# A change to a kernel

A Trainium2 kernel in raw Bass. Each change is traced through the code before it is run; then its result is given, and at the end why.

## The inputs

From the reference program:

~~~python
D_MODEL = 1024
BATCH = 1
SEQ = 256
DEPTH = 1
DEC_BATCH = 1
DEC_SEQ = 64
PAST_LEN = 128
CHUNK = 64
LEFT_CHUNKS = 8
ATT_WINDOW = LEFT_CHUNKS * CHUNK
BAND = ATT_WINDOW + CHUNK
N_HEADS = 16
HEAD_DIM = 64
D_ATT = N_HEADS * HEAD_DIM
MAX_REL = 128
N_REL = 2 * MAX_REL + 1
D_CONV = D_MODEL
CONV_WIDTH = 31
N_EXPERTS = 32
TOP_K = 4
D_EXPERT = D_MODEL
SWIGLU_LIMIT = 7.0
SWIGLU_ALPHA = 1.702
MOE_BLOCK = 128
LN_EPS = 1e-5
NEG_INF = -1e30
DN_ALPHA = (2 * DEPTH) ** 0.25
DN_BETA = (8 * DEPTH) ** -0.25
C_IN = 3 * D_ATT + 2 * D_CONV + 2 * D_MODEL
SPLITS = (D_ATT, 2 * D_ATT, 3 * D_ATT, 3 * D_ATT + D_CONV, 3 * D_ATT + 2 * D_CONV,
          3 * D_ATT + 2 * D_CONV + D_MODEL)
kernel_name = 'streaming_band_attn_conformer_conv_moe'
~~~

The reference program's inputs, by name, type and shape:

~~~text
x_prompt: float32 [1, 256, 1024]
x_sample: float32 [1, 64, 1024]
cache_k: float32 [1, 1, 128, 16, 64]
cache_v: float32 [1, 1, 128, 16, 64]
state_conv: float32 [1, 1, 30, 1024]
w_in: float32 [1, 1024, 7168]
b_in: float32 [1, 7168]
rel_bias: float32 [1, 16, 257]
w_att_o: float32 [1, 1024, 1024]
w_dw: float32 [1, 31, 1024]
b_dw: float32 [1, 1024]
conv_ln_g: float32 [1, 1024]
conv_ln_b: float32 [1, 1024]
w_pw: float32 [1, 1024, 1024]
w_out: float32 [1, 1024, 1024]
b_out: float32 [1, 1024]
ln1_g: float32 [1, 1024]
ln1_b: float32 [1, 1024]
w_router: float32 [1, 1024, 32]
b_router: float32 [1, 32]
w_gate: float32 [1, 32, 1024, 1024]
b_gate: float32 [1, 32, 1024]
w_up: float32 [1, 32, 1024, 1024]
b_up: float32 [1, 32, 1024]
w_down: float32 [1, 32, 1024, 1024]
b_down: float32 [1, 32, 1024]
ln2_g: float32 [1, 1024]
ln2_b: float32 [1, 1024]
~~~

## The kernel

This version passes the check below. Parts that the changes do not touch are left out, as marked.

~~~python
from contextlib import ExitStack
import concourse.bass as bass
from concourse import mybir
ALU = mybir.AluOpType
ACT = mybir.ActivationFunctionType
AXX = mybir.AxisListType.X
F32 = mybir.dt.float32
BF16 = mybir.dt.bfloat16
F16 = mybir.dt.float16
I32 = mybir.dt.int32
U32 = mybir.dt.uint32
P = 128
D = 1024
KC = D // P
NP_, NS_ = 256, 64
T = NP_ + NS_
TT = [(0, 128), (128, 128), (256, 64)]
H, HD = 16, 64
PAIRS = H // 2
PAST = 128
KW = 31
HALO = KW - 1
UEXT = 384
US = HALO + NP_ + HALO
CONVN = NP_ + HALO + NS_
E = 32
TOPK = 4
SLOTS = 32
Q = P // SLOTS
MAXB = T // SLOTS
MAXREL = 128
NREL = 2 * MAXREL + 1
REV = 384
ALPHA = 2.0 ** 0.25
EPS = 1e-5
LIMIT = 7.0
SW_ALPHA = 1.702
SCALE = HD ** -0.5
NEG = -1e30
def encoder_step(nc, x_prompt, x_sample, cache_k, cache_v, state_conv, w_in, b_in, rel_bias, w_att_o,
# ... lines 41 to 43 left out
    rev_dram = nc.dram_tensor("rev_bias", [H, REV], F32, kind="Internal").ap()
    def rows(ap):
        return ap[0].rearrange("(c p) n -> p c n", p=P)
    w_in_v = rows(w_in).rearrange("p c (b s n) -> p c b s n", s=2, n=512)
    w_pw_v, w_att_v, w_out_v = (rows(w).rearrange("p c (s n) -> p c s n", s=2) for w in (w_pw, w_att_o, w_out))
    wg_v, wu_v = (w[0].rearrange("e (p c) n -> e p c n", p=P) for w in (w_gate, w_up))
    wd_v = w_down[0].rearrange("e (q p j) n -> e p q (j n)", q=Q, j=2)
# ... lines 51 to 57 left out
    with ctx:
        WB = KC * D
        S0 = 6 * WB
        SB = ctx.enter_context(nc.sbuf_tensor("SB", [P, S0 + 7902], F32))
        PS = ctx.enter_context(nc.psum_tensor("PS", [P, 8, 512], F32))
        def view(off, *dims, rows=P):
            n = 1
            for d in dims:
                n *= d
            ap = SB[0:rows, off:off + n]
            if len(dims) == 2:
                ap = ap.rearrange("p (a b) -> p a b", a=dims[0])
            if len(dims) == 3:
                ap = ap.rearrange("p (a b c) -> p a b c", a=dims[0], b=dims[1])
            return ap
        def view16(off, dt, *dims, rows=P):
            n = 1
            for d in dims:
                n *= d
            ap = SB[0:rows, off:off + (n + 1) // 2].bitcast(dt)
            if len(dims) == 2:
                ap = ap.rearrange("p (a b) -> p a b", a=dims[0])
            if len(dims) == 3:
                ap = ap.rearrange("p (a b c) -> p a b c", a=dims[0], b=dims[1])
            return ap
        wbuf = [view(i * WB, KC, D) for i in range(6)]
        WG, WU, WD = (wbuf[2], wbuf[0]), (wbuf[1], wbuf[5]), (wbuf[4], wbuf[3])
        ring = [view(s * 4096, KC, 512) for s in range(2)]
        qT = view(WB, KC, T)
        kT = view(WB + 5120, KC, T)
# ... lines 88 to 127 left out
        M0 = S0 + 5120
        tin = view(M0, 256)
        xg = view(M0 + 256, 2, Q, SLOTS)
        hT = view(M0 + 512, 2, Q, SLOTS)
        ysb = view(M0 + 768, 256)
        scat = view(M0 + 1024, T)
        bias_hm = view16(M0 + 1344, BF16, 2, 2, 256)
        bias_lo = view16(M0 + 2522, BF16, 2, 256)
# ... lines 136 to 139 left out
        rankT = view16(M0 + 2208, F16, T, rows=E)
# ... lines 141 to 145 left out
        hot = view16(M0 + 2464, BF16, 2)
        hot16 = view16(M0 + 2465, F16, 2, rows=E)
        slotno = view(M0 + 2778, 1)
        slotcol = view(M0 + 2466, MAXB)
# ... lines 150 to 192 left out
        def sem(name):
            if name not in sems:
                sems[name] = ctx.enter_context(nc.semaphore(name))
            return sems[name]
        def apart(eng):
            eng.wait_ge(sem("tables_done"), 1)
        def load_halves(eng, buf, src, name, used=None, count=None):
            step = src.shape[1] // 2
            for h in range(2):
                if used is not None:
                    eng.wait_ge(sem(used[h]), count)
                eng.dma_start(buf[:, 4 * h:4 * h + 4, :], src[:, step * h:step * h + step, :]).then_inc(sem(f"{name}_{h}"), 16)
        def weights(v, e):
            return v[bass.ds(e, 1)].rearrange("a p c n -> p (a c) n")
        def by_chunk(row):
            return row.rearrange("p (q c) -> p q c", c=KC)
        def x_part(tt, half):
            if tt < 2:
                return xs[:, D * tt + 512 * half:D * tt + 512 * half + 512]
            return xs[64 * half:64 * half + 64, 2 * D:2 * D + 512]
        block = ctx.enter_context(nc.Block())
        @block.sync
        def _(sp):
            for tt in range(2):
                sp.dma_start(xtok[:, tt, :], x_prompt[0, P * tt:P * tt + P, :]).then_inc(sem(f"x{tt}_in"), 16)
            sp.dma_start(xtok[0:NS_, 2, :], x_sample[0]).then_inc(sem("x2_in"), 16)
            for s in range(2):
                sp.dma_start(ring[s], w_in_v[:, :, 3, s, :]).then_inc(sem(f"ring{s}"), 16)
            sp.dma_start(ck_tok, ck_v).then_inc(sem("ck_in"), 16)
            sp.dma_start(cv_tok, cv_v).then_inc(sem("cv_in"), 16)
            sp.dma_start(bv_bc, b_in[:, 2 * D:3 * D].broadcast_to([P, D])).then_inc(sem("bv_in"), 16)
            sp.dma_start(bout_bc, b_out.broadcast_to([P, D])).then_inc(sem("bout_in"), 16)
            for k in range(Q):
                r, c = slice(32 * k, 32 * k + 32), slice(256 * k, 256 * k + 256)
                two = slice(512 * (k // 2), 512 * (k // 2) + 512)
                for which, b in enumerate((b_gate, b_up)):
                    sp.dma_start(raw_hm[r, which, :], b[0, :, two]).then_inc(sem("bias_in"), 16)
                    sp.dma_start(raw_lo[r, which, :], b[0, :, c]).then_inc(sem("bias_in"), 16)
                sp.dma_start(ysb[r, :], b_down[0, :, c]).then_inc(sem("bdown_in"), 16)
            def group(s, src, user, count):
                sp.wait_ge(sem(user), count)
                sp.dma_start(ring[s], src).then_inc(sem(f"ring{s}"), 16)
            with sp.Fori(1, 4) as i:
                for s in range(2):
# ... lines 237 to 240 left out
            for s in range(2):
                group(s, w_in_v[:, :, 2, s, :], "proj_mm", 44 + 4 * s)
            sp.dma_start(nks_v[0:PAST - NS_], ck_v[NS_:PAST]).then_inc(sem("kv_out"), 16)
            sp.dma_start(nvs_v[0:PAST - NS_], cv_v[NS_:PAST]).then_inc(sem("kv_out"), 16)
            sp.wait_ge(sem("convout_ready"), 4)
            sp.dma_start(new_conv_p[0, 0], convout[:, 0, :]).then_inc(sem("conv_out"), 16)
            sp.dma_start(new_conv_s[0, 0], convout[:, 1, :]).then_inc(sem("conv_out"), 16)
            def bias_rows(k):
                return bass.AP(tensor=rev_dram.tensor, offset=k * (H // 2) * REV, ap=[[1, P], [REV, H // 2], [1, 2 * P]])
# ... lines 250 to 256 left out
            sp.dma_start(nvp_v, vtok[:, 0:2, :]).then_inc(sem("v_out"), 16)
            sp.dma_start(nvs_v[PAST - NS_:PAST], vtok[0:NS_, 2, :]).then_inc(sem("v_out"), 16)
            for s in range(2):
                group(s, w_att_v[:, :, s, :], "pw_mm", 4 * (s + 1))
            sp.wait_ge(sem("p_mm"), PAIRS)
            load_halves(sp, WG[0], wg_v[0], "wg0")
            sp.wait_ge(sem("o_mm"), PAIRS)
            sp.wait_ge(sem("bias_ready"), 1)
            sp.dma_start(ln1g_bc, ln1_g.broadcast_to([P, D])).then_inc(sem("ln1_in"), 16)
            sp.dma_start(ln1b_bc, ln1_b.broadcast_to([P, D])).then_inc(sem("ln1_in"), 16)
            sp.dma_start(wr, w_router[0].rearrange("(p c) n -> p c n", p=P)).then_inc(sem("wr_in"), 16)
            sp.dma_start(br_bc, b_router.broadcast_to([P, E])).then_inc(sem("wr_in"), 16)
            for s in range(2):
                group(s, w_out_v[:, :, s, :], "ao_mm", 4 * (s + 1))
            sp.wait_ge(sem("ktok_ready"), 6)
            sp.dma_start(nkp_v, ktok[:, 0:2, :]).then_inc(sem("k_out"), 16)
            sp.dma_start(nks_v[PAST - NS_:PAST], ktok[0:NS_, 2, :]).then_inc(sem("k_out"), 16)
            sp.wait_ge(sem("ktok_mm"), 6)
            load_halves(sp, WU[0], wu_v[0], "wu0")
            sp.wait_ge(sem("mix_ready"), KC)
            load_halves(sp, WD[0], wd_v[0], "wd0")
            sp.wait_ge(sem("out_mm"), 3)
            load_halves(sp, WG[1], wg_v[1], "wg1")
            sp.wait_ge(sem("k_out"), 32)
            load_halves(sp, WU[1], wu_v[1], "wu1")
            sp.wait_ge(sem("v_out"), 32)
            sp.wait_ge(sem("logit_mm"), 2)
            load_halves(sp, WD[1], wd_v[1], "wd1")
            sp.wait_ge(sem("tables_done"), 1)
            with sp.Fori(1, E // 2) as q:
                for par in range(2):
                    used = sp.value_load(tbl[0:1, bass.ds(q * 2 + (par - 1), 1)], min_val=1, max_val=200)
                    e = sp.value_load(order[0:1, bass.ds(q * 2 + par, 1)], min_val=0, max_val=E - 1)
                    load_halves(sp, WG[par], weights(wg_v, e), f"wg{par}", ["gate_half", "gate_done"], used)
                    load_halves(sp, WU[par], weights(wu_v, e), f"wu{par}", ["up_half", "up_done"], used)
                    load_halves(sp, WD[par], weights(wd_v, e), f"wd{par}", ["down_half", "down_done"], used)
            used = sp.value_load(tbl[0:1, E - 1:E], min_val=1, max_val=200)
            sp.wait_ge(sem("gate_done"), used)
            sp.dma_start(WG[0][:, 0, :], ln2_g.broadcast_to([P, D])).then_inc(sem("ln2_in"), 16)
            sp.dma_start(WG[0][:, 1, :], ln2_b.broadcast_to([P, D])).then_inc(sem("ln2_in"), 16)
            for tt in range(2):
                sp.wait_ge(sem("y_ready"), tt + 1)
                sp.dma_start(y_prompt[0, P * tt:P * tt + P, :], WG[0][:, 2 + tt, :]).then_inc(sem("y_out"), 16)
            sp.wait_ge(sem("y_ready"), 3)
            sp.dma_start(y_sample[0], WG[0][0:NS_, 4, :]).then_inc(sem("y_out"), 16)
            sp.wait_ge(sem("y_out"), 48)
            sp.wait_ge(sem("kv_out"), 32)
            sp.wait_ge(sem("conv_out"), 32)
        @block.gpsimd
        def _(pool):
            n = [0]
            def link(ins):
                n[0] += 1
                ins.then_inc(sem("pool_chain"), 1)
                pool.wait_ge(sem("pool_chain"), n[0])
# ... lines 312 to 321 left out
            pool.iota(iota, [[1, E]], base=0, channel_multiplier=0,
                      allow_small_or_imprecise_dtypes=True).then_inc(sem("iota_ready"), 1)
            pool.iota(slotbase, [[SLOTS, MAXB]], base=0, channel_multiplier=0,
                      allow_small_or_imprecise_dtypes=True).then_inc(sem("iota_ready"), 1)
            pool.wait_ge(sem("ident_ready"), 1)
            pool.wait_ge(sem("iota_ready"), 2)
# ... lines 328 to 333 left out
            for tt, (_, r) in enumerate(TT):
                link(pool.tensor_scalar(xtok[0:r, tt, :], xtok[0:r, tt, :], ALPHA, None, ALU.mult))
                pool.tensor_tensor(xtok[0:r, tt, :], xtok[0:r, tt, :], bout_bc[0:r], ALU.add).then_inc(sem("xr_ready"), 1)
                pool.wait_ge(sem("xr_ready"), tt + 1)
            pool.wait_ge(sem("bias_in"), 256)
# ... lines 339 to 343 left out
            for part in range(2):
                link(pool.tensor_copy(bias_lo, raw_lo))
                link(pool.tensor_tensor(raw_lo, raw_lo, bias_lo, ALU.subtract))
            pool.tensor_copy(bias_lo, raw_lo).then_inc(sem("bias_ready"), 1)
            pool.wait_ge(sem("bias_ready"), 1)
            link(pool.memset(tri, 1.0))
# ... lines 350 to 377 left out
                    pool.wait_ge(sem("bc_mm"), i + 1)
                    pool.wait_ge(sem("tables_done"), 1)
                    pool.tensor_copy(hot[:, 0:1], onehot[:, bass.ds(e, 1)]).then_inc(sem("hot_ready"), 1)
                    pool.tensor_copy(hot16[:, 0:1], onehot[0:E, bass.ds(e, 1)]).then_inc(sem("hot_ready"), 1)
# ... lines 382 to 386 left out
        def _(act):
# ... lines 388 to 396 left out
            def tile(i, s, t, dst, func, col):
                act.wait_ge(sem("proj_mm"), i * 8 + (s * 4 + t + 1))
                c = s * 4 + t
                act.activation(dst[:, bass.ds(c, 1), :].rearrange("p a n -> p (a n)"), PS[:, t, 0:T], func,
                               bias=parT[:, bass.ds(col + c, 1)]).then_inc(sem("proj_evac"), 1)
# ... lines 402 to 431 left out
            for c in range(KC):
                act.activation(zc[:, c, :], zc[:, c, :], ACT.Silu, bias=parT[:, 72 + c:73 + c],
                               scale=parT[:, 64 + c:65 + c]).then_inc(sem("z_ready"), 1)
            def exps(j):
                pr = probs[j % 2]
                act.wait_ge(sem("scores_ready"), j + 1)
                k = 6 * (j % 2)
                for a, (o, w) in enumerate([(0, 256), (256, 256), (512, 128), (640, 128), (768, 192)]):
                    ins = act.activation(pr[:, o:o + w], pr[:, o:o + w], ACT.Exp, bias=nmax[:, k + a:k + a + 1],
                                         accum_out=psumr[:, k + a:k + a + 1])
                ins.then_inc(sem("exp_done"), 1)
            def evac_p(j):
                pt = pT[j % 2]
                act.wait_ge(sem("p_mm"), j + 1)
                if j == 0:
                    act.wait_ge(sem("conv_out"), 32)
                act.copy(pt[:, 0:512], PS[:, 3, :])
                act.copy(pt[:, 512:896], PS[:, 4, 0:384])
                act.copy(pt[0:64, 896:1024], PS[0:64, 4, 384:512]).then_inc(sem("pT_ready"), 1)
            def evac_o(j):
                act.wait_ge(sem("o_mm"), j + 1)
                act.copy(oT[:, j, :], PS[:, 5, 0:T]).then_inc(sem("o_ready"), 1)
            exps(0)
            for j in range(PAIRS + 1):
# ... lines 456 to 460 left out
            for b in range(6):
                tt, half = b // 2, b % 2
                r = TT[tt][1]
                act.wait_ge(sem("ktok_mm"), b + 1)
                act.copy(ktok[0:r, tt, half * 512:half * 512 + 512], PS[0:r, 4 + b % 4, :]).then_inc(sem("ktok_ready"), 1)
            def std1(tt):
                r = TT[tt][1]
                act.wait_ge(sem("var1"), tt + 1)
                act.activation(rstd[0:r, tt:tt + 1], mv[0:r, tt, 1:2], ACT.Sqrt, bias=eps_c[0:r]).then_inc(sem("std1"), 1)
            def turned_x1(tt):
                act.wait_ge(sem("x1T_mm"), tt + 1)
                act.copy(x1T[:, :, P * tt:P * tt + P], PS[:, 2 * tt:2 * tt + 2, :].rearrange("p b (c n) -> p (b c) n", c=4))\
                   .then_inc(sem("x1T_a"), 1)
            act.wait_ge(sem("xr_ready"), 3)
            act.copy(xtok[64:128, 2, 512:D], xtok[0:64, 2, 512:D]).then_inc(sem("xr2_ready"), 1)
            std1(0)
            act.wait_ge(sem("v_out"), 32)
# ... lines 478 to 485 left out
            act.wait_ge(sem("rankT_mm"), 1)
            act.copy(rankT, PS[0:E, 5, 0:T]).then_inc(sem("rankT_ready"), 1)
            def gathered():
                act.copy(tin, PS[:, 2, 0:256]).then_inc(sem("tin_x"), 1)
            def turned():
                act.copy(xg, PS[:, 3, 256:512].rearrange("p (j q s) -> p j q s", j=2, q=Q)).then_inc(sem("xg_ready"), 1)
            act.wait_ge(sem("gath_mm"), 2)
            gathered()
            act.wait_ge(sem("trx_mm"), 1)
            turned()
            act.wait_ge(sem("tables_done"), 1)
            total = act.value_load(tbl[0:1, E:E + 1], min_val=1, max_val=200)
            with act.Fori(0, total) as i:
                act.wait_ge(sem("gmin"), i + 1)
                act.wait_ge(sem("trx_mm"), i + 1)
                act.activation(tin, PS[:, 0, 0:256], ACT.Sigmoid, scale=SW_ALPHA).then_inc(sem("sig"), 1)
                act.wait_ge(sem("trh_mm"), i + 1)
                act.copy(hT, PS[:, 3, 0:256].rearrange("p (j q s) -> p j q s", j=2, q=Q)).then_inc(sem("hT_ready"), 1)
                act.wait_ge(sem("gath_mm"), i + 3)
                gathered()
                act.wait_ge(sem("trx_mm"), i + 2)
                turned()
                act.wait_ge(sem("down_done"), i + 1)
                act.copy(ysb, PS[:, 2, 256:512]).then_inc(sem("y_sb"), 1)
            for tt, (_, r) in enumerate(TT):
                if tt == 1:
# ... lines 512 to 519 left out
                act.activation(WG[0][0:r, 2 + tt, :], src, ACT.Identity,
                               bias=shift[0:r, tt:tt + 1], scale=rstd[0:r, tt:tt + 1]).then_inc(sem("norm2"), 1)
        @block.vector
        def _(dve):
            n = [0]
            def link(ins):
                n[0] += 1
                ins.then_inc(sem("dve_chain"), 1)
                dve.wait_ge(sem("dve_chain"), n[0])
# ... lines 529 to 544 left out
            for c in range(KC):
                dve.wait_ge(sem("proj_evac"), 4 + 8 + c + 1)
                dve.tensor_tensor(uext[:, c, HALO:HALO + NP_], ua[:, c, 0:NP_], ub[:, c, 0:NP_], ALU.mult).then_inc(sem("u_ready"), 1)
                dve.tensor_tensor(uext[:, c, US:US + NS_], ua[:, c, NP_:T], ub[:, c, NP_:T], ALU.mult).then_inc(sem("u_ready"), 1)
            dve.wait_ge(sem("iota_ready"), 2)
            dve.wait_ge(sem("onehot_ready"), Q)
# ... lines 551 to 556 left out
            for c in range(KC):
                dve.tensor_scalar(yc[:, c, :], uext[:, c, 0:CONVN], dwT[:, c, 0:1], parT[:, 56 + c:57 + c],
                                  ALU.mult, ALU.add).then_inc(sem("conv"), 1)
            with dve.Fori(1, KW) as k:
                for c in range(KC):
# ... lines 562 to 568 left out
            def over_chunks(ap, n):
                return ap.rearrange("p (a n) -> p a n", a=1).broadcast_to([P, KC, n])
# ... lines 571 to 575 left out
            def values(s, tt):
                dve.wait_ge(sem("v_mm"), [(0, 0), (0, 1), (0, 2), (1, 0), (1, 1)].index((s, tt)) + 1)
                for s in range(2) if tt == 2 else [s]:
                    c = slice(512 * s, 512 * s + 512)
                    r = slice(0, P) if tt < 2 else slice(64 * s, 64 * s + 64)
                    dve.tensor_tensor(vtok[0:TT[tt][1], tt, c], PS[r, 2 * s + tt if tt < 2 else 6, :], bv_bc[r, c], ALU.add)\
                       .then_inc(sem("v_ready"), 1)
# ... lines 583 to 592 left out
            def bias_cols(ap, b0, w):
                top = 2 * P - 1 - b0
                return ap[:, :, top:top - w:-1] if top >= w else ap[:, :, top::-1]
# ... lines 596 to 617 left out
            def normalise(j):
                pr = probs[j % 2]
                k = 6 * (j % 2)
                dve.wait_ge(sem("exp_done"), j + 1)
                link(dve.reciprocal(rsum[:, k:k + 5], psumr[:, k:k + 5]))
                for a, (o, n, w) in enumerate([(0, 2, 256), (512, 2, 128), (768, 1, 192)]):
                    v = pr[:, o:o + n * w].rearrange("p (h k) -> p h k", h=n)
                    ins = dve.tensor_tensor(v, v, rsum[:, k + 2 * a:k + 2 * a + n].rearrange("p (h a) -> p h a", a=1)
                                            .broadcast_to([P, n, w]), ALU.mult)
                ins.then_inc(sem("probs_ready"), 1)
# ... lines 628 to 680 left out
            def largest(tiles, bank):
                n = tiles.stop - tiles.start
                link(dve.tensor_tensor(lg[:, tiles, :], PS[:, bank, 0:n * E].rearrange("p (t e) -> p t e", t=n),
                                       br_bc.rearrange("p (a e) -> p a e", a=1).broadcast_to([P, n, E]), ALU.add))
                for tt in range(tiles.start, tiles.stop):
                    ins = dve.max(top8[:, tt, :], lg[:, tt, :])
                link(ins)
                dve.tensor_scalar(ntop[:, tiles], top8[:, tiles, 0], -1.0, None, ALU.mult).then_inc(sem("top_ready"), 1)
# ... lines 689 to 695 left out
                def by_expert(v):
                    return v.rearrange("p (k a) -> p k a", a=1).broadcast_to([P, n * TOPK, E])
# ... lines 698 to 731 left out
            link(dve.tensor_tensor(rank, PS[:, 7, 0:3 * E].rearrange("p (t e) -> p t e", t=3), chosen, ALU.mult))
            dve.tensor_scalar(rank, rank, -1.0, None, ALU.add).then_inc(sem("rank_ready"), 1)
            total_row = PS[0:E, 7, 3 * E:4 * E]
            dve.scalar_tensor_tensor(key, total_row, 64.0, tie, ALU.mult, ALU.subtract)
# ... lines 736 to 740 left out
            link(dve.tensor_reduce(above, key, AXX, ALU.add))
            dve.tensor_scalar(at_place, above_at, above, None, ALU.is_equal).then_inc(sem("at_place_ready"), 1)
            dve.wait_ge(sem("gT_mm"), 1)
            dve.tensor_copy(scat, PS[:, 4, 0:T]).then_inc(sem("scat_ready"), 1)
            dve.wait_ge(sem("order_mm"), 1)
            dve.tensor_copy(order, PS[0:1, 6, E:2 * E])
# ... lines 747 to 768 left out
            link(ins)
            def add_tile(i, tt):
                dve.wait_ge(sem("comb_mm"), i * 3 + (tt + 1))
                if tt < 2:
                    y = yacc[:, D * tt:D * tt + D].rearrange("p (q n) -> p q n", q=Q)
                    ps = PS[:, 4:8, 0:256]
                else:
                    y = yacc[:, 2 * D:2 * D + 512].rearrange("p (b n) -> p b n", b=2)
                    ps = PS[:, 4:6, 0:256]
                dve.scalar_tensor_tensor(y, ps, gcol[:, tt:tt + 1], y, ALU.mult, ALU.add).then_inc(sem("yadd"), 1)
            with dve.Fori(0, E) as k:
                first = dve.value_load(tbl[0:1, bass.ds(k, 1)], min_val=0, max_val=200)
                blocks = dve.value_load(nblk[0:1, bass.ds(k, 1)], min_val=1, max_val=MAXB)
                e = dve.value_load(order[0:1, bass.ds(k, 1)], min_val=0, max_val=E - 1)
                with dve.Fori(0, blocks) as b:
                    i = first + b
                    dve.wait_ge(sem("gate_done"), i + 1)
                    dve.tensor_scalar(PS[:, 0, 0:256], PS[:, 0, 0:256], LIMIT, None, ALU.min).then_inc(sem("gmin"), 1)
                    dve.wait_ge(sem("sig"), i + 1)
                    dve.tensor_tensor(tin, tin, PS[:, 0, 0:256], ALU.mult).then_inc(sem("gsig"), 1)
                    add_tile(i, 0)
                    dve.wait_ge(sem("up_done"), i + 1)
                    dve.tensor_scalar(PS[:, 1, 0:256], PS[:, 1, 0:256], LIMIT, -LIMIT, ALU.min, ALU.max).then_inc(sem("upc"), 1)
                    dve.wait_ge(sem("gsig"), i + 2)
                    dve.wait_ge(sem("upc"), i + 1)
                    dve.scalar_tensor_tensor(tin, PS[:, 1, 0:256], 1.0, tin, ALU.add, ALU.mult).then_inc(sem("h_ready"), 1)
                    add_tile(i, 1)
                    add_tile(i, 2)
                    dve.wait_ge(sem("yadd"), i * 3 + 6)
                    dve.wait_ge(sem("tables_done"), 1)
                    dve.tensor_copy(gcol.rearrange("p (t a) -> p t a", a=1), gates[:, :, bass.ds(e, 1)]).then_inc(sem("gcol_set"), 1)
                    dve.wait_ge(sem("bc_mm"), i + 2)
                    dve.wait_ge(sem("tables_done"), 1)
                    dve.tensor_scalar(scat[:, 0:256], PS[:, 0, 256:512], slotcol[:, bass.ds(b, 1)], None, ALU.is_equal)
                    dve.tensor_scalar(scat[:, 256:T], PS[:, 1, 256:256 + NS_], slotcol[:, bass.ds(b, 1)], None, ALU.is_equal)\
                       .then_inc(sem("scat_ready"), 1)
                    dve.wait_ge(sem("gcol_set"), i + 1)
            total = dve.value_load(tbl[0:1, E:E + 1], min_val=1, max_val=200)
            def var2(tt, src):
                r = TT[tt][1]
                for s in range(2):
                    ins = dve.bn_stats(stats[0:r, tt, 6 * s:6 * s + 6], src[0:r, 512 * s:512 * s + 512])
                link(ins)
                dve.bn_aggr(mv[0:r, tt, :], stats[0:r, tt, :]).then_inc(sem("var2"), 1)
            def shift2(tt):
                r = TT[tt][1]
                dve.wait_ge(sem("var2"), tt + 1)
                dve.wait_ge(sem("std2"), tt + 1)
                link(dve.reciprocal(rstd[0:r, tt:tt + 1], rstd[0:r, tt:tt + 1]))
                dve.scalar_tensor_tensor(shift[0:r, tt:tt + 1], mv[0:r, tt, 0:1], -1.0, rstd[0:r, tt:tt + 1],
                                         ALU.mult, ALU.mult).then_inc(sem("shift2"), 1)
            def affine2(tt):
                r = TT[tt][1]
                v = WG[0][0:r, 2 + tt, :]
                dve.wait_ge(sem("norm2"), tt + 1)
                link(dve.tensor_tensor(v, v, WG[0][0:r, 0, :], ALU.mult))
                dve.tensor_tensor(v, v, WG[0][0:r, 1, :], ALU.add).then_inc(sem("y_ready"), 1)
            add_tile(total, 0)
            dve.wait_ge(sem("yadd"), total * 3 + 4)
# ... lines 828 to 842 left out
        def _(pe):
            def tr(out, in_):
                k = in_.shape[0]
                return pe.transpose(out, in_, ident[0:k, 0:k])
# ... lines 847 to 854 left out
            pe.wait_ge(sem("xT_ready"), 5)
            tr(PS[:, 4, 0:80], par_rows).then_inc(sem("par_mm"), 1)
            pe.wait_ge(sem("xT_ready"), KC)
            def channels(s, wait_bank):
                for t in range(4):
                    wait_bank(t)
                    for c in range(KC):
                        ins = pe.matmul(PS[:, t, 0:T], ring[s][:, c, P * t:P * t + P], xT[:, c, :],
                                        start=(c == 0), stop=(c == KC - 1))
                    ins.then_inc(sem("proj_mm"), 1)
            def proj(i):
                for s in range(2):
                    pe.wait_ge(sem(f"ring{s}"), i * 16 + 16)
                    channels(s, lambda t: pe.wait_ge(sem("proj_evac"), i * 8 + (4 * s + t + 1)))
# ... lines 869 to 897 left out
            def values(s, tt):
                t0, r = TT[tt]
                for c in range(KC):
                    if tt < 2:
                        ins = pe.matmul(PS[:, 2 * s + tt, :], xT[:, c, t0:t0 + r], ring[s][:, c, :],
                                        start=(c == 0), stop=(c == KC - 1))
                    else:
                        for s in range(2):
                            ins = pe.matmul(PS[64 * s:64 * s + 64, 6, :], xT[:, c, t0:t0 + r], ring[s][:, c, :],
                                            start=(c == 0), stop=(c == KC - 1))
                ins.then_inc(sem("v_mm"), 1)
# ... lines 909 to 933 left out
            def pointwise(j, part):
                s, t = j // 4, j % 4
                if part == 0:
                    if t == 0:
                        pe.wait_ge(sem(f"ring{s}"), 16 * 8)
                    if j >= 2:
                        pe.wait_ge(sem("pw_evac"), j - 1)
                for c in range(4 * part, 4 * part + 4):
                    ins = pe.matmul(PS[:, 6 + j % 2, 0:T], ring[s][:, c, P * t:P * t + P], zc[:, c, :],
                                    start=(c == 0), stop=(c == KC - 1))
                if part == 1:
                    ins.then_inc(sem("pw_mm"), 1)
            def transpose_probs(j):
                pr = probs[j % 2]
                pe.wait_ge(sem("probs_ready"), j + 1)
                if j >= 1:
                    pe.wait_ge(sem("pT_ready"), j)
                for h in range(2):
                    for kt in range(2):
                        tr(PS[:, 3, (2 * h + kt) * P:(2 * h + kt) * P + P], pr[:, 256 * h + P * kt:256 * h + P * kt + P])
                    tr(PS[:, 4, P * h:P * h + P], pr[:, 512 + P * h:512 + P * h + P])
                tr(PS[:, 4, 256:384], pr[:, 768:896])
                tr(PS[0:64, 4, 384:512], pr[:, 896:960]).then_inc(sem("p_mm"), 1)
# ... lines 957 to 1022 left out
            def turn_x1(tt):
                r = TT[tt][1]
                pe.wait_ge(sem("x1_ready"), tt + 1)
                for c in range(KC):
                    src = x_part(tt, c // 4)[:, P * (c % 4):P * (c % 4) + P]
                    o = 64 * (c // 4) if tt == 2 else 0
                    out = PS[:, 2 * tt + c // 4, P * (c % 4):P * (c % 4) + P] if tt < 2 else PS[:, 4 + 3 * (c // 4), 64 * (c % 4):64 * (c % 4) + 64]
                    ins = pe.transpose(out, src, ident[o:o + r, o:o + r])
                ins.then_inc(sem("x1T_mm"), 1)
            def logits(tt):
                t0, r = TT[tt]
                for c in range(KC):
                    for o in range(0, P, r):
                        ins = pe.matmul(PS[o:o + r, 5 + tt // 2, E * (tt % 2):E * (tt % 2) + E], x1T[:, c, t0:t0 + r], wr[:, c, :],
                                        start=(c == 0), stop=(c == KC - 1))
                return ins
# ... lines 1039 to 1050 left out
            def ranked(out, tt):
                m = TT[tt][1]
                for s in range(tt + 1):
                    r = TT[s][1]
                    for o in range(0, P, m):
                        w = ones16[0:r, 0:m] if s < tt else tri[0:r, 0:m]
                        ins = pe.matmul(out[o:o + m], w, chosen[0:r, s, :], start=(s == 0), stop=(s == tt))
                return ins
# ... lines 1059 to 1077 left out
            def gather(sel):
                for tt in range(3):
                    for q in range(Q):
                        k = slice(256 * (q % 2), 256 * (q % 2) + 256)
                        r = slice(0, P) if tt < 2 else slice(64 * (q // 2), 64 * (q // 2) + 64)
                        ins = pe.matmul(PS[32 * q:32 * q + 32, 2, 0:256], sel[r, tt, :], x_part(tt, q // 2)[:, k],
                                        start=(tt == 0), stop=(tt == 2))
                ins.then_inc(sem("gath_mm"), 1)
            def turn_x(need):
                pe.wait_ge(sem("tin_x"), need)
                for j in range(2):
                    ins = tr(PS[:, 3, 256 + P * j:256 + P * j + P], tin[:, P * j:P * j + P])
                ins.then_inc(sem("trx_mm"), 1)
            def gate_or_up(bank, buf, loaded, count, which, half, done, hot_count=None):
                for c in range(KC):
                    if c % 4 == 0:
                        pe.wait_ge(sem(f"{loaded}_{c // 4}"), count)
                    if c == 4 and hot_count is not None:
                        pe.wait_ge(sem("hot_ready"), hot_count)
                    for q in range(Q):
                        ins = pe.matmul(PS[32 * q:32 * q + 32, bank, 0:256], xg[:, c % 2, c // 2, :],
                                        buf[:, c, 256 * q:256 * q + 256], start=(c == 0), stop=False)
                    if c == KC // 2 - 1:
                        ins.then_inc(sem(half), 1)
                for q in range(Q):
                    r = slice(64 * (q // 2), 64 * (q // 2) + 64)
                    pe.matmul(PS[32 * q:32 * q + 32, bank, 0:256], hot[r, 0:1].broadcast_to([64, SLOTS]), bias_hm[r, which, q % 2, :],
                              start=False, stop=False)
                for q in range(Q):
                    r = slice(32 * q, 32 * q + 32)
                    ins = pe.matmul(PS[r, bank, 0:256], hot[r, 0:1].broadcast_to([32, SLOTS]), bias_lo[r, which, :],
                                    start=False, stop=True)
                ins.then_inc(sem(done), 1)
            def combine(i, tt):
                pe.wait_ge(sem("yadd"), i * 3 + (3 + tt))
                for q in range(Q):
                    r = slice(32 * q, 32 * q + 32)
                    if tt < 2:
                        out = PS[:, 4 + q, 0:256]
                    else:
                        out = PS[64 * (q // 2):64 * (q // 2) + 64, 4 + q % 2, 0:256]
                    ins = pe.matmul(out, scat[r, TT[tt][0]:sum(TT[tt])], ysb[r, :], start=True, stop=True)
                ins.then_inc(sem("comb_mm"), 1)
# ... lines 1121 to 1127 left out
            with pe.Fori(0, E // 2) as q:
                three = pe.value_load(tbl3[0:1, bass.ds(q, 1)], min_val=0, max_val=200 * 65793)
                starts = [three & 255, (three >> 8) & 255, three >> 16]
                for par in range(2):
                    with pe.Fori(starts[par], starts[par + 1]) as i:
                        pe.wait_ge(sem("xg_ready"), i + 1)
                        pe.wait_ge(sem("gsig"), i + 1)
                        pe.wait_ge(sem("scat_ready"), i + 1)
                        gate_or_up(0, WG[par], f"wg{par}", q * 16 + 16, 0, "gate_half", "gate_done", i * 2 + 2)
                        pe.wait_ge(sem("y_sb"), i + 1)
                        combine(i, 0)
                        pe.wait_ge(sem("h_ready"), i + 1)
                        gate_or_up(1, WU[par], f"wu{par}", q * 16 + 16, 1, "up_half", "up_done")
                        combine(i, 1)
                        pe.wait_ge(sem("sel_ready"), i + 3)
                        pe.wait_ge(sem("tin_x"), i + 1)
                        gather(sel)
                        pe.wait_ge(sem("hT_ready"), i + 1)
                        pe.wait_ge(sem("h_ready"), i + 2)
                        for j in range(2):
                            ins = tr(PS[:, 3, P * j:P * j + P], tin[:, j:256:2])
                        ins.then_inc(sem("trh_mm"), 1)
                        who = hot16[:, 0:1].broadcast_to([E, P])
                        pe.matmul(PS[:, 0, 256:512], who, rankT[:, 0:256], start=True, stop=True)
                        pe.matmul(PS[:, 1, 256:256 + NS_], who, rankT[:, 256:T], start=True, stop=True).then_inc(sem("bc_mm"), 1)
                        combine(i, 2)
                        turn_x(i + 2)
                        pe.wait_ge(sem("hT_ready"), i + 2)
                        for ck in range(KC):
                            if ck % 4 == 0:
                                pe.wait_ge(sem(f"wd{par}_{ck // 4}"), q * 16 + 16)
                            for n in range(Q):
                                ins = pe.matmul(PS[32 * n:32 * n + 32, 2, 256:512], hT[:, ck % 2, ck // 2, :],
                                                WD[par][:, ck, 256 * n:256 * n + 256], start=(ck == 0), stop=(ck == KC - 1))
                            if ck == KC // 2 - 1:
                                ins.then_inc(sem("down_half"), 1)
                        ins.then_inc(sem("down_done"), 1)
            total = pe.value_load(tbl[0:1, E:E + 1], min_val=1, max_val=200)
            pe.wait_ge(sem("y_sb"), total + 1)
            pe.wait_ge(sem("scat_ready"), total + 1)
            for tt in range(3):
                combine(total, tt)
_INS = ["x_prompt", "x_sample", "cache_k", "cache_v", "state_conv", "w_in", "b_in", "rel_bias", "w_att_o",
        "w_dw", "b_dw", "conv_ln_g", "conv_ln_b", "w_pw", "w_out", "b_out", "ln1_g", "ln1_b", "w_router",
        "b_router", "w_gate", "b_gate", "w_up", "b_up", "w_down", "b_down", "ln2_g", "ln2_b"]
_OUTS = [(1, 256, 1024), (1, 64, 1024), (1, 1, 256, 16, 64), (1, 1, 256, 16, 64), (1, 1, 30, 1024),
         (1, 1, 128, 16, 64), (1, 1, 128, 16, 64), (1, 1, 30, 1024)]
def kernel(**inputs):
# ... lines 1176 to 1182 left out
    for name in _INS:
        a = _np.ascontiguousarray(inputs[name])
        arrays[f"in_{name}_dram"] = a
        args.append(nc.dram_tensor(f"in_{name}_dram", a.shape, _mybir.dt.from_np(a.dtype), kind="ExternalInput").ap())
    for i, shape in enumerate(_OUTS):
        args.append(nc.dram_tensor(f"out_{i}_dram", shape, _mybir.dt.float32, kind="ExternalOutput").ap())
# ... lines 1189 to 1192 left out
~~~

## The check

Each version is built for the chip and then run in the instruction-level simulator with its race detector on. The run must end, and the outputs must be finite and agree with the reference within bounds. A version can fail by a data race, a semaphore race, a deadlock, NaN or inf, wrong values, a read of memory that it has not written, or a refusal by the build. The simulator fills memory that was never written with NaN and refuses most reads of bytes that still belong to an earlier tile.

## Change 1, to the kernel above

~~~diff
--- before.py
+++ after.py
@@ -81,7 +81,9 @@
                 ap = ap.rearrange("p (a b c) -> p a b c", a=dims[0], b=dims[1])
             return ap
         wbuf = [view(i * WB, KC, D) for i in range(6)]
-        WG, WU, WD = (wbuf[2], wbuf[0]), (wbuf[1], wbuf[5]), (wbuf[4], wbuf[3])
+        WG, WU, WD = (wbuf[1], wbuf[0]), (wbuf[2], wbuf[3]), (wbuf[4], wbuf[5])
+        every = SB[:, 0:6 * WB].rearrange("p (m c n) -> p m c n", m=6, c=KC)
+        WGU = every[:, 1:3], every[:, 0:4:3]
         ring = [view(s * 4096, KC, 512) for s in range(2)]
         qT = view(WB, KC, T)
         kT = view(WB + 5120, KC, T)
@@ -129,6 +131,7 @@
         tin = view(M0, 256)
         xg = view(M0 + 256, 2, Q, SLOTS)
         hT = view(M0 + 512, 2, Q, SLOTS)
+        sg = view(M0 + 512, 256)
         ysb = view(M0 + 768, 256)
         scat = view(M0 + 1024, T)
         bias_hm = view16(M0 + 1344, BF16, 2, 2, 256)
@@ -196,12 +199,9 @@
             return sems[name]
         def apart(eng):
             eng.wait_ge(sem("tables_done"), 1)
-        def load_halves(eng, buf, src, name, used=None, count=None):
+        def load_half(eng, h, buf, src, name):
             step = src.shape[1] // 2
-            for h in range(2):
-                if used is not None:
-                    eng.wait_ge(sem(used[h]), count)
-                eng.dma_start(buf[:, 4 * h:4 * h + 4, :], src[:, step * h:step * h + step, :]).then_inc(sem(f"{name}_{h}"), 16)
+            eng.dma_start(buf[:, 4 * h:4 * h + 4, :], src[:, step * h:step * h + step, :]).then_inc(sem(f"{name}_{h}"), 16)
         def weights(v, e):
             return v[bass.ds(e, 1)].rearrange("a p c n -> p (a c) n")
         def by_chunk(row):
@@ -259,7 +259,8 @@
             for s in range(2):
                 group(s, w_att_v[:, :, s, :], "pw_mm", 4 * (s + 1))
             sp.wait_ge(sem("p_mm"), PAIRS)
-            load_halves(sp, WG[0], wg_v[0], "wg0")
+            for h in range(2):
+                load_half(sp, h, WU[0], wu_v[0], "wu0")
             sp.wait_ge(sem("o_mm"), PAIRS)
             sp.wait_ge(sem("bias_ready"), 1)
             sp.dma_start(ln1g_bc, ln1_g.broadcast_to([P, D])).then_inc(sem("ln1_in"), 16)
@@ -272,26 +273,35 @@
             sp.dma_start(nkp_v, ktok[:, 0:2, :]).then_inc(sem("k_out"), 16)
             sp.dma_start(nks_v[PAST - NS_:PAST], ktok[0:NS_, 2, :]).then_inc(sem("k_out"), 16)
             sp.wait_ge(sem("ktok_mm"), 6)
-            load_halves(sp, WU[0], wu_v[0], "wu0")
+            for h in range(2):
+                load_half(sp, h, WG[0], wg_v[0], "wg0")
             sp.wait_ge(sem("mix_ready"), KC)
-            load_halves(sp, WD[0], wd_v[0], "wd0")
+            for h in range(2):
+                load_half(sp, h, WD[0], wd_v[0], "wd0")
             sp.wait_ge(sem("out_mm"), 3)
-            load_halves(sp, WG[1], wg_v[1], "wg1")
+            for h in range(2):
+                load_half(sp, h, WG[1], wg_v[1], "wg1")
             sp.wait_ge(sem("k_out"), 32)
-            load_halves(sp, WU[1], wu_v[1], "wu1")
+            for h in range(2):
+                load_half(sp, h, WD[1], wd_v[1], "wd1")
             sp.wait_ge(sem("v_out"), 32)
             sp.wait_ge(sem("logit_mm"), 2)
-            load_halves(sp, WD[1], wd_v[1], "wd1")
+            for h in range(2):
+                load_half(sp, h, WU[1], wu_v[1], "wu1")
             sp.wait_ge(sem("tables_done"), 1)
             with sp.Fori(1, E // 2) as q:
                 for par in range(2):
                     used = sp.value_load(tbl[0:1, bass.ds(q * 2 + (par - 1), 1)], min_val=1, max_val=200)
                     e = sp.value_load(order[0:1, bass.ds(q * 2 + par, 1)], min_val=0, max_val=E - 1)
-                    load_halves(sp, WG[par], weights(wg_v, e), f"wg{par}", ["gate_half", "gate_done"], used)
-                    load_halves(sp, WU[par], weights(wu_v, e), f"wu{par}", ["up_half", "up_done"], used)
-                    load_halves(sp, WD[par], weights(wd_v, e), f"wd{par}", ["down_half", "down_done"], used)
+                    for h, read in enumerate(("gu_half", "gu_read")):
+                        sp.wait_ge(sem(read), used)
+                        load_half(sp, h, WG[par], weights(wg_v, e), f"wg{par}")
+                        load_half(sp, h, WU[par], weights(wu_v, e), f"wu{par}")
+                    for h, read in enumerate(("down_half", "down_done")):
+                        sp.wait_ge(sem(read), used)
+                        load_half(sp, h, WD[par], weights(wd_v, e), f"wd{par}")
             used = sp.value_load(tbl[0:1, E - 1:E], min_val=1, max_val=200)
-            sp.wait_ge(sem("gate_done"), used)
+            sp.wait_ge(sem("gu_read"), used)
             sp.dma_start(WG[0][:, 0, :], ln2_g.broadcast_to([P, D])).then_inc(sem("ln2_in"), 16)
             sp.dma_start(WG[0][:, 1, :], ln2_b.broadcast_to([P, D])).then_inc(sem("ln2_in"), 16)
             for tt in range(2):
@@ -488,7 +498,7 @@
             def gathered():
                 act.copy(tin, PS[:, 2, 0:256]).then_inc(sem("tin_x"), 1)
             def turned():
-                act.copy(xg, PS[:, 3, 256:512].rearrange("p (j q s) -> p j q s", j=2, q=Q)).then_inc(sem("xg_ready"), 1)
+                act.copy(xg, PS[:, 0, 0:256].rearrange("p (j q s) -> p j q s", j=2, q=Q)).then_inc(sem("xg_ready"), 1)
             act.wait_ge(sem("gath_mm"), 2)
             gathered()
             act.wait_ge(sem("trx_mm"), 1)
@@ -497,10 +507,8 @@
             total = act.value_load(tbl[0:1, E:E + 1], min_val=1, max_val=200)
             with act.Fori(0, total) as i:
                 act.wait_ge(sem("gmin"), i + 1)
-                act.wait_ge(sem("trx_mm"), i + 1)
-                act.activation(tin, PS[:, 0, 0:256], ACT.Sigmoid, scale=SW_ALPHA).then_inc(sem("sig"), 1)
+                act.activation(sg, tin, ACT.Sigmoid, scale=SW_ALPHA).then_inc(sem("sig"), 1)
                 act.wait_ge(sem("trh_mm"), i + 1)
-                act.copy(hT, PS[:, 3, 0:256].rearrange("p (j q s) -> p j q s", j=2, q=Q)).then_inc(sem("hT_ready"), 1)
                 act.wait_ge(sem("gath_mm"), i + 3)
                 gathered()
                 act.wait_ge(sem("trx_mm"), i + 2)
@@ -782,26 +790,25 @@
                 e = dve.value_load(order[0:1, bass.ds(k, 1)], min_val=0, max_val=E - 1)
                 with dve.Fori(0, blocks) as b:
                     i = first + b
-                    dve.wait_ge(sem("gate_done"), i + 1)
-                    dve.tensor_scalar(PS[:, 0, 0:256], PS[:, 0, 0:256], LIMIT, None, ALU.min).then_inc(sem("gmin"), 1)
+                    add_tile(i, 0)
+                    add_tile(i, 1)
+                    dve.wait_ge(sem("gu_done"), i + 1)
+                    dve.tensor_scalar(tin, PS[:, 0, 0:256], LIMIT, None, ALU.min).then_inc(sem("gmin"), 1)
+                    dve.tensor_scalar(PS[:, 0, 256:512], PS[:, 0, 256:512], LIMIT, -LIMIT, ALU.min, ALU.max).then_inc(sem("upc"), 1)
                     dve.wait_ge(sem("sig"), i + 1)
-                    dve.tensor_tensor(tin, tin, PS[:, 0, 0:256], ALU.mult).then_inc(sem("gsig"), 1)
-                    add_tile(i, 0)
-                    dve.wait_ge(sem("up_done"), i + 1)
-                    dve.tensor_scalar(PS[:, 1, 0:256], PS[:, 1, 0:256], LIMIT, -LIMIT, ALU.min, ALU.max).then_inc(sem("upc"), 1)
+                    dve.tensor_tensor(tin, tin, sg, ALU.mult).then_inc(sem("gsig"), 1)
+                    dve.wait_ge(sem("upc"), i + 1)
                     dve.wait_ge(sem("gsig"), i + 2)
-                    dve.wait_ge(sem("upc"), i + 1)
-                    dve.scalar_tensor_tensor(tin, PS[:, 1, 0:256], 1.0, tin, ALU.add, ALU.mult).then_inc(sem("h_ready"), 1)
-                    add_tile(i, 1)
+                    dve.scalar_tensor_tensor(tin, PS[:, 0, 256:512], 1.0, tin, ALU.add, ALU.mult).then_inc(sem("h_ready"), 1)
+                    dve.wait_ge(sem("trh_mm"), i + 1)
+                    dve.tensor_copy(hT, PS[:, 3, 0:256].rearrange("p (j q s) -> p j q s", j=2, q=Q)).then_inc(sem("hT_ready"), 1)
                     add_tile(i, 2)
                     dve.wait_ge(sem("yadd"), i * 3 + 6)
                     dve.wait_ge(sem("tables_done"), 1)
                     dve.tensor_copy(gcol.rearrange("p (t a) -> p t a", a=1), gates[:, :, bass.ds(e, 1)]).then_inc(sem("gcol_set"), 1)
                     dve.wait_ge(sem("bc_mm"), i + 2)
                     dve.wait_ge(sem("tables_done"), 1)
-                    dve.tensor_scalar(scat[:, 0:256], PS[:, 0, 256:512], slotcol[:, bass.ds(b, 1)], None, ALU.is_equal)
-                    dve.tensor_scalar(scat[:, 256:T], PS[:, 1, 256:256 + NS_], slotcol[:, bass.ds(b, 1)], None, ALU.is_equal)\
-                       .then_inc(sem("scat_ready"), 1)
+                    dve.tensor_scalar(scat, PS[:, 1, 0:T], slotcol[:, bass.ds(b, 1)], None, ALU.is_equal).then_inc(sem("scat_ready"), 1)
                     dve.wait_ge(sem("gcol_set"), i + 1)
             total = dve.value_load(tbl[0:1, E:E + 1], min_val=1, max_val=200)
             def var2(tt, src):
@@ -1086,28 +1093,23 @@
             def turn_x(need):
                 pe.wait_ge(sem("tin_x"), need)
                 for j in range(2):
-                    ins = tr(PS[:, 3, 256 + P * j:256 + P * j + P], tin[:, P * j:P * j + P])
+                    ins = tr(PS[:, 0, P * j:P * j + P], tin[:, P * j:P * j + P])
                 ins.then_inc(sem("trx_mm"), 1)
-            def gate_or_up(bank, buf, loaded, count, which, half, done, hot_count=None):
-                for c in range(KC):
-                    if c % 4 == 0:
-                        pe.wait_ge(sem(f"{loaded}_{c // 4}"), count)
-                    if c == 4 and hot_count is not None:
-                        pe.wait_ge(sem("hot_ready"), hot_count)
-                    for q in range(Q):
-                        ins = pe.matmul(PS[32 * q:32 * q + 32, bank, 0:256], xg[:, c % 2, c // 2, :],
-                                        buf[:, c, 256 * q:256 * q + 256], start=(c == 0), stop=False)
-                    if c == KC // 2 - 1:
-                        ins.then_inc(sem(half), 1)
+            def gate_up(par, c):
+                for q in range(Q):
+                    ins = pe.matmul(PS[32 * q:32 * q + 32, 0, :].rearrange("p (w n) -> p w n", w=2), xg[:, c % 2, c // 2, :],
+                                    WGU[par][:, :, c, 256 * q:256 * q + 256], start=(c == 0), stop=False)
+                return ins
+            def gate_up_bias():
                 for q in range(Q):
                     r = slice(64 * (q // 2), 64 * (q // 2) + 64)
-                    pe.matmul(PS[32 * q:32 * q + 32, bank, 0:256], hot[r, 0:1].broadcast_to([64, SLOTS]), bias_hm[r, which, q % 2, :],
-                              start=False, stop=False)
+                    pe.matmul(PS[32 * q:32 * q + 32, 0, :].rearrange("p (w n) -> p w n", w=2), hot[r, 0:1].broadcast_to([64, SLOTS]),
+                              bias_hm[r, :, q % 2, :], start=False, stop=False)
                 for q in range(Q):
                     r = slice(32 * q, 32 * q + 32)
-                    ins = pe.matmul(PS[r, bank, 0:256], hot[r, 0:1].broadcast_to([32, SLOTS]), bias_lo[r, which, :],
-                                    start=False, stop=True)
-                ins.then_inc(sem(done), 1)
+                    ins = pe.matmul(PS[r, 0, :].rearrange("p (w n) -> p w n", w=2), hot[r, 0:1].broadcast_to([32, SLOTS]),
+                                    bias_lo[r], start=False, stop=True)
+                ins.then_inc(sem("gu_done"), 1)
             def combine(i, tt):
                 pe.wait_ge(sem("yadd"), i * 3 + (3 + tt))
                 for q in range(Q):
@@ -1131,25 +1133,32 @@
                 for par in range(2):
                     with pe.Fori(starts[par], starts[par + 1]) as i:
                         pe.wait_ge(sem("xg_ready"), i + 1)
-                        pe.wait_ge(sem("gsig"), i + 1)
-                        pe.wait_ge(sem("scat_ready"), i + 1)
-                        gate_or_up(0, WG[par], f"wg{par}", q * 16 + 16, 0, "gate_half", "gate_done", i * 2 + 2)
-                        pe.wait_ge(sem("y_sb"), i + 1)
-                        combine(i, 0)
-                        pe.wait_ge(sem("h_ready"), i + 1)
-                        gate_or_up(1, WU[par], f"wu{par}", q * 16 + 16, 1, "up_half", "up_done")
-                        combine(i, 1)
+                        for c in range(KC):
+                            if c % 4 == 0:
+                                pe.wait_ge(sem(f"wg{par}_{c // 4}"), q * 16 + 16)
+                                pe.wait_ge(sem(f"wu{par}_{c // 4}"), q * 16 + 16)
+                            if c == KC - 1:
+                                pe.wait_ge(sem("hot_ready"), i * 2 + 2)
+                            ins = gate_up(par, c)
+                            if c == 0:
+                                pe.wait_ge(sem("y_sb"), i + 1)
+                                pe.wait_ge(sem("scat_ready"), i + 1)
+                                combine(i, 0)
+                            if c == 3:
+                                ins.then_inc(sem("gu_half"), 1)
+                                combine(i, 1)
+                            if c == KC - 1:
+                                ins.then_inc(sem("gu_read"), 1)
+                        gate_up_bias()
                         pe.wait_ge(sem("sel_ready"), i + 3)
                         pe.wait_ge(sem("tin_x"), i + 1)
                         gather(sel)
-                        pe.wait_ge(sem("hT_ready"), i + 1)
+                        who = hot16[:, 0:1].broadcast_to([E, P])
+                        pe.matmul(PS[:, 1, 0:T], who, rankT, start=True, stop=True).then_inc(sem("bc_mm"), 1)
                         pe.wait_ge(sem("h_ready"), i + 2)
                         for j in range(2):
                             ins = tr(PS[:, 3, P * j:P * j + P], tin[:, j:256:2])
                         ins.then_inc(sem("trh_mm"), 1)
-                        who = hot16[:, 0:1].broadcast_to([E, P])
-                        pe.matmul(PS[:, 0, 256:512], who, rankT[:, 0:256], start=True, stop=True)
-                        pe.matmul(PS[:, 1, 256:256 + NS_], who, rankT[:, 256:T], start=True, stop=True).then_inc(sem("bc_mm"), 1)
                         combine(i, 2)
                         turn_x(i + 2)
                         pe.wait_ge(sem("hT_ready"), i + 2)
~~~

### Trace

Step 1, the diff in order.
- Buffers: `WG` = wbuf 1, 0; `WU` = wbuf 2, 3; `WD` = wbuf 4, 5. `WGU` pairs gate with up.
- `sg` is placed at `M0 + 512`, the bytes of `hT`.
- `load_halves` becomes `load_half`; the waits move to the caller.
- SP prologue: four of the six loads are renamed. SP loop: waits on `gu_half`, `gu_read`, `down_half`, `down_done`. The `ln2` load waits on `gu_read`.
- ACT: `turned` reads bank 0, sigmoid goes from `tin` to `sg`, and the `hT` copy and the `trx_mm` i+1 wait go.
- DVE: both early `add_tile` calls come first; `gmin` writes `tin`; up sits in bank 0 columns 256:512; DVE copies `hT`; `scat` comes from bank 1.
- PE: `turn_x` writes bank 0; `gate_up` covers 512 columns; combines sit inside the chunk loop; the rank broadcast moves before `h_ready` into bank 1. Removed waits: `gsig` i+1, `h_ready` i+1, `hT_ready` i+1.

Step 2, weight views. `every[:, 1:3]` is wbuf 1 and 2, which are `WG[0]` and `WU[0]`. `every[:, 0:4:3]` is wbuf 0 and 3, which are `WG[1]` and `WU[1]`. Does the step fit? It is 3 * 8192 = 24576 elements. The Trainium skill's SBUF page describes a 16-bit step field that refuses 32768; 24576 is below that even as a signed value. The moving operand is [128, 2, 256], 512 columns, and the output is one 2 KiB bank.

Step 3, prologue loads by physical buffer. After `p_mm`: wbuf 2 before and after. After `ktok_mm`: wbuf 1 both times. After `mix_ready`: wbuf 4. After `out_mm`: wbuf 0. After `k_out`: wbuf 5. After `v_out` and `logit_mm`: wbuf 3. Every region keeps its own guard.

Step 4, SP loop. For q=1, par=0, `used = tbl[1]`, the end of expert 0's blocks. `gu_half` rises on the last c=3 matmul, after chunks 0 to 3 of both matrices are read. `gu_read` rises on the last c=7 matmul. The loads name the matching halves. PE waits `q * 16 + 16` on both `wg` and `wu` at c=0 and c=4: 16 at q=0, 32 at q=1, 256 at q=15. At the tail, `tbl[31]` is the start of expert 31, so expert 30 has finished with `WG[0]`; expert 31 uses wbuf 0, 3 and 5. The `ln2` rows in wbuf 1 are safe.

Step 5, accumulation in bank 0. Each q writes its own quadrant, and `start=(c == 0)` clears that quadrant over the whole bank. Gate and up are now one group, so neither start can clear the other's bits. Combines in between use banks 4 to 7. `bias_hm[r, :, q % 2, :]` is [64, 2, 256] and `bias_lo[r]` is [32, 2, 256]; both match the [32, 2, 256] output. No fault in shape or group.

Step 6, can ACT and DVE meet in bank 0? ACT reads it only in `turned`, and PE waits `xg_ready` i+1 before `gate_up`; DVE then waits `gu_done` i+1. Sigmoid reads SBUF now, so DVE's in-place clamp of 256:512 has no partner. PE rewrites bank 0 in `turn_x(i + 2)` only after `h_ready` i+2, when DVE has read up. ACT's next read needs `trx_mm` i+2.

Step 7, `tin`. DVE's new write is `dve.tensor_scalar(tin, PS[:, 0, 0:256], ...)`. Is the previous `turn_x` read finished? ACT waited `trx_mm` i+1 before raising `xg_ready` i+1; PE waited for that before the matmuls leading to `gu_done` i+1. The chain is explicit. ACT reads `tin` after `gmin`; DVE overwrites it after `sig`; the final product waits `gsig` i+2 and `upc`. `gathered` overwrites it after `trh_mm` i+1, which follows `h_ready`.

Step 8, the `sg`/`hT` alias. Block 0: ACT writes `sg`, DVE reads it, then waits `gsig` 2 and later `trh_mm` 1 before writing `hT`. PE reads `hT` after `hT_ready` 2. Block 1: ACT's `sg` write follows its own `down_done` 1 wait for `ysb`, so the down matmuls have read `hT`. The same order repeats for a middle block and the last. DVE reading bank 3 is met by no PE write there: the next transpose comes after PE's `hT_ready` i+2 wait.

Step 9, removed PE waits. For i >= 1, `h_ready` i+1 and `hT_ready` i+1 were met inside iteration i-1, and `gsig` i+1 precedes `h_ready` i+1. At i=0 each count of 1 comes from left-out lines; what they protected is not visible. `hT_ready` 2 still needs both the initial increment and DVE's, so one alone cannot satisfy it.

Step 10, bank 1 and `scat`. The broadcast writes `PS[:, 1, 0:T]`, 320 columns. The previous reader is DVE's `scat` in block i-1; PE waited `scat_ready` i+1 at c=0 (1 at i=0, initial copy from bank 4). `hot_ready` i*2+2 is waited at c=7, before bias and broadcast. Pool's next `hot` write waits `bc_mm` i+2, an increment behind every bias matmul; the TensorE page says matmuls complete in program order. `scat` is overwritten after `comb_mm` i*3+3, so `combine(i, 2)` has read it.

Step 11, could the chunk loop deadlock? `combine(i, 0)` needs `yadd` 3i+3, reached after block i-1 given the initial 3. It raises `comb_mm` 3i+1; DVE is already at `add_tile(i, 0)` and gives 3i+4; `combine(i, 1)` proceeds, and `add_tile(i, 1)` gives 3i+5. DVE waits `gu_done`, which needs neither `gmin` nor `sig`. `h_ready` then frees `trh_mm`, DVE copies `hT`, and `combine(i, 2)` already has 3i+5. ACT gets `gath_mm` i+3 and gives `tin_x` i+2. DVE's `bc_mm` i+2 was raised before the transposes. `total` closes with 3 total + 3 for the final combine. No cycle.

Step 12, bank 2. `gather` follows the `y_sb` i+1 wait at c=0, so ACT has left columns 256:512. The down matmuls follow `turn_x`'s `tin_x` i+2, so ACT has left 0:256.

Step 13, prologue. The first `turn_x` now lands in bank 0 instead of 3. Its latest visible earlier use is tile 0's transpose, read by ACT before `x1T_a`; logits need that copy. Some other uses are in left-out lines. The early `add_tile(0, 0)` waits `comb_mm` 1 and follows `link(ins)`; the `gcol` setup is unseen.

Step 14, weighing. The printed lines show no unordered pair, cycle or wrong shape. The riskiest access is the `sg` write over `hT`, closed by `act.wait_ge(sem("down_done"), i + 1)` in the block before. The remaining doubt is the left-out prologue's use of bank 0. The forecast is a pass.

Verdict before the run: it passes the check (chance of passing: 82 in 100).

### Result

The version passed the check. It also gave the right result on a Trainium2 chip.

## Why change 1 passed

A near version failed with a data race:

~~~text
RaceCondition: Single-core race (core 0)
READ(SB) without proper synchronization with prior op WRITE(SB) which is DVE instruction #508, but this READ is only synchronized with DVE instructions through #507.
Prior Instruction I-1910 : DVE TensorTensor wait:S[sig]>=R[DVE_tmp_1904] out=[dt.float32@SB_set+54272:[[57054, 128], [1, 256]]] in=[dt.float32@SB_set+54272:[[57054, 128], [1, 256]], dt.float32@SB_set+54784:[[57054, 128], [1, 256]]] op=AluOpType.mult  update:S[gsig]++1
[cut]
~~~

From that version to this one:

~~~diff
--- before.py
+++ after.py
@@ -499,5 +499,5 @@
                 act.copy(tin, PS[:, 2, 0:256]).then_inc(sem("tin_x"), 1)
             def turned():
-                act.copy(xg, PS[:, 3, 256:512].rearrange("p (j q s) -> p j q s", j=2, q=Q)).then_inc(sem("xg_ready"), 1)
+                act.copy(xg, PS[:, 0, 0:256].rearrange("p (j q s) -> p j q s", j=2, q=Q)).then_inc(sem("xg_ready"), 1)
             act.wait_ge(sem("gath_mm"), 2)
             gathered()
@@ -799,5 +799,5 @@
                     dve.tensor_tensor(tin, tin, sg, ALU.mult).then_inc(sem("gsig"), 1)
                     dve.wait_ge(sem("upc"), i + 1)
-                    dve.wait_ge(sem("gsig"), i + 1)
+                    dve.wait_ge(sem("gsig"), i + 2)
                     dve.scalar_tensor_tensor(tin, PS[:, 0, 256:512], 1.0, tin, ALU.add, ALU.mult).then_inc(sem("h_ready"), 1)
                     dve.wait_ge(sem("trh_mm"), i + 1)
@@ -1094,5 +1094,5 @@
                 pe.wait_ge(sem("tin_x"), need)
                 for j in range(2):
-                    ins = tr(PS[:, 3, 256 + P * j:256 + P * j + P], tin[:, P * j:P * j + P])
+                    ins = tr(PS[:, 0, P * j:P * j + P], tin[:, P * j:P * j + P])
                 ins.then_inc(sem("trx_mm"), 1)
             def gate_up(par, c):
@@ -1138,4 +1138,6 @@
                                 pe.wait_ge(sem(f"wg{par}_{c // 4}"), q * 16 + 16)
                                 pe.wait_ge(sem(f"wu{par}_{c // 4}"), q * 16 + 16)
+                            if c == KC - 1:
+                                pe.wait_ge(sem("hot_ready"), i * 2 + 2)
                             ins = gate_up(par, c)
                             if c == 0:
@@ -1148,5 +1150,4 @@
                             if c == KC - 1:
                                 ins.then_inc(sem("gu_read"), 1)
-                        pe.wait_ge(sem("hot_ready"), i * 2 + 2)
                         gate_up_bias()
                         pe.wait_ge(sem("sel_ready"), i + 3)
~~~

The easiest place to break is DVE's in-place product on `tin`. `dve.tensor_tensor(tin, tin, sg, ALU.mult)` writes it, and `scalar_tensor_tensor` then reads it on the same engine. `dve.wait_ge(sem("gsig"), i + 2)` keeps this right. The printed waits count from a first increment made in left-out lines, so at block 0 `gsig` is already 1 and this block's product makes it 2.

The near version waited for `i + 1`, a count met before this block's product completes. Its message names the write: the DVE TensorTensor with output at 54272 (`tin`), second input at 54784 (`sg`) and update `S[gsig]++1`. That is #508, while the read was ordered only through #507. The message cuts off the reader. It is likely the `scalar_tensor_tensor`, since the count before it is the line that differs.

The deciding rule is in the VectorE page of the Trainium skill: queue order and the pipeline flush do not make a same-engine read-after-write safe, and a semaphore does. The message applies the same rule.

The shared bytes of `sg` and `hT` also hold. ACT's next sigmoid follows its `down_done` wait, which follows the down matmuls that read `hT`.

The trace in hindsight. The forecast was right. Step 7 decided the `tin` hazard: "the final product waits `gsig` i+2 and `upc`". It gave that wait only a clause, and step 14 ranked the `sg`/`hT` alias above it, but both were closed with the right lines. Step 11's counts recount: `yadd` 3i+3, 3i+4 and 3i+5 free the three combines. 

Steps 9, 11 and 13 rested in part on left-out lines: the first increments, the earlier use of bank 0, and the `gcol` setup. The simulator pass settles those for the checker. The chip run gave the right result.

To carry over. When an in-place chain on VectorE is rebuilt around a counted semaphore, work out the count held before the first trip and check that each wait needs this trip's increment, even between neighbouring instructions of one engine.
